# A change to a kernel

A Trainium2 kernel in raw Bass. Each change is traced through the code before it is run; then its result is given, and at the end why.

## The inputs

From the reference program:

~~~python
D_MODEL = 1024
BATCH = 1
SEQ = 512
DEPTH = 1
HGRN_EXPAND = 128
HGRN_WIDTH = D_MODEL
HGRN_HEADS = HGRN_WIDTH // HGRN_EXPAND
HGRN_HEAD_V = HGRN_WIDTH // HGRN_HEADS
HGRN_CHUNK = 16
POOL_WINDOWS = (2, 4, 8, 16)
POOL_GROUPS = len(POOL_WINDOWS)
POOL_WIDTH = D_MODEL
POOL_GROUP_DIM = POOL_WIDTH // POOL_GROUPS
D_FF = 4 * D_MODEL
IN_COLS = 4 * HGRN_WIDTH + POOL_WIDTH + 2 * D_MODEL
DEEPNORM_ALPHA = (2.0 * DEPTH) ** 0.25
DEEPNORM_BETA = (8.0 * DEPTH) ** -0.25
LN_EPS = 1e-5
RMS_EPS = 1e-6
DEPTH_2 = 2
HEAD_DIM = 64
FOX_HEADS = 8
RET_HEADS = 8
FOX_WIDTH = FOX_HEADS * HEAD_DIM
RET_WIDTH = RET_HEADS * HEAD_DIM
EVEN_MIX_WIDTH = FOX_WIDTH + RET_WIDTH
FOX_Q_BLOCK = 128
RET_CHUNK = 128
EVEN_SIZES = (FOX_WIDTH, FOX_WIDTH, FOX_WIDTH, FOX_HEADS, RET_WIDTH, RET_WIDTH, RET_WIDTH, EVEN_MIX_WIDTH)
EVEN_IN = sum(EVEN_SIZES)
EVEN_SPLITS = tuple(int(v) for v in np.cumsum(EVEN_SIZES)[:-1])
NSA_HEADS = 16
NSA_KV_GROUPS = 4
N_BRANCH = 3
CMP_BLOCK = 32
def setup_inputs(seed=0):
    out = dict(first_inputs(seed))
    for name, value in second_inputs(seed + 1).items():
        if name != "x":
            out[name + "_2"] = value
    return out
def setup_inputs(seed=0):
    import zlib
    import numpy as np
    out = dict(_drawn_inputs(seed))
    spreads = {}
    factors = {'lb_logits': 5.079,
     'hgrn_norm_g': 6.294,
     'pool_scale': 3.667,
     'even_b_f_2': 41.875,
     'even_gn_g_2': 2.906,
     'odd_norm_g_2': 3.447,
     'odd_b_gate_2': 7.003,
     'odd_pe_k_2': 8.0,
     'odd_pe_v_2': 3.591}
    for name, (base, spread) in spreads.items():
        noise = np.random.default_rng([zlib.crc32(name.encode()), seed]).standard_normal(out[name].shape)
        drawn = base * np.exp(spread * noise) if base else spread * noise
        out[name] = __import__('jax').numpy.asarray(drawn.astype(out[name].dtype))
    for name, factor in factors.items():
        out[name] = (out[name] * factor).astype(out[name].dtype)
    return out
~~~

## The kernel

This version passes the check below. Parts that the changes do not touch are left out, as marked.

~~~python
from contextlib import ExitStack
import numpy as np
import concourse.bass as bass
from concourse import mybir
F32 = mybir.dt.float32
U32 = mybir.dt.uint32
F16 = mybir.dt.float16
BF16 = mybir.dt.bfloat16
ALU = mybir.AluOpType
ACT = mybir.ActivationFunctionType
AX_X = mybir.AxisListType.X
RMAX = bass.bass_isa.ReduceOp.max
P = 128
SEQ = 512
DM = 1024
TT = SEQ // P
KC = DM // P
SLOTW = 256
# ... lines 19 to 22 left out
LEAST = 2.0 ** -100
HEADS_H = 8
CH = 16
D_FF = 4 * DM
HD = 64
# ... lines 28 to 33 stand in the diff
ALPHA = 2.0 ** 0.25
BIG = 1e30
def bf16_bits(x):
    u = np.ascontiguousarray(x, np.float32).view(np.uint32).astype(np.uint64)
    return ((u + 0x7FFF + ((u >> 16) & 1)) >> 16).astype(np.uint16)
# ... lines 39 to 42 left out
def constants():
    p = np.arange(P)
    c = {}
    c["ident"] = np.eye(P, dtype=np.float32)
    c["ones"] = np.ones((P, P), np.float32)
    c["half_mean"] = np.kron(np.eye(2), np.full((HD, HD), 1.0 / HD)).astype(np.float32)
# ... lines 49 to 70 left out
    tok = (np.arange(TT)[None, :] * P + p[:, None])[:, :, None]
# ... lines 72 to 85 left out
    both = np.stack([up, dn])
# ... lines 87 to 92 left out
    return bass.AP(tensor=x.tensor, offset=x.offset + first, ap=[list(x.ap[0]), [step, TT], [1, width]])
def slopes():
    return [float(np.float32(2.0 ** (-8.0 * (h + 1) / NH))) for h in range(NH)]
def build(nc, a, out):
# ... lines 97 to 99 left out
    with ctx:
# ... lines 101 to 107 left out
        slab = [sb(f"slab{i}", [P, 8, SEQ]) for i in range(6)]
        side = sb("side", [P, 18, SEQ])
        res = side[:, 0:8, :].rearrange("p (t h) n -> p t (h n)", t=TT)
        scr = sb("scr", [P, 6, SEQ])
        ident = sb("ident", [P, P])
# ... lines 113 to 125 left out
        bgate = sb("bgate", [P, 48])
        gates = sb("gates", [P, TT, 48])
# ... lines 128 to 136 left out
        hbias = sb("hbias", [P, 4])
        bank = ctx.enter_context(nc.psum_tensor("bank", [P, 8, SEQ], F32))
        ps = [bank[:, i, :] for i in range(8)]
        SA, SB = ps[0:4], ps[4:8]
        block = ctx.enter_context(nc.Block())
        stream = []
        PAIRED = {"o1", "dn3", "oe", "oo"}
        def cols(w, c0, n=SLOTW):
            return w[:, c0:c0 + n].rearrange("(k p) n -> p k n", p=P)
        def add(key, w, c0, n, tiles=2):
            for i, c in enumerate(range(0, n, SLOTW)):
                m = min(SLOTW, n - c)
                last = 15 if key in PAIRED and i == 2 else tiles * (i + 1)
# ... lines 150 to 162 left out
        MLP = [("up", 0), ("up", 1), ("dn", 0), ("up", 2), ("dn", 1), ("up", 3), ("dn", 2), ("dn", 3)]
# ... lines 164 to 173 left out
        add("qr", W, 1544, 512)
        add("kr", W, 2056, 512)
        add("vr", W, 2568, 512, 4)
        add("ze", W, 3080, 1024)
        add("oe", a["even_w_out_2"][0], 0, 1024, 4)
# ... lines 179 to 191 stand in the diff
        add("oo", a["odd_w_out_2"][0], 0, 1024, 4)
        SPLIT = {"pool", "gb", "f", "q", "v", "og", "ga", "wa", "up0", "up1", "up2", "up3", "dn0", "dn1", "dn2", "dn3", "qf", "kf", "vf", "fl", "qr",
                 "kr", "vr", "ze", "kc", "vc", "ks", "kw", "vs", "vw", "gl", "qo", "zo"}
        split_slots = [i for i, (key, *_) in enumerate(stream) if key in SPLIT]
        NSPLIT = len(split_slots)
# ... lines 197 to 218 left out
        def split_index(key, slot=0):
            return split_slots.index(slot_at(key, slot))
        def undo(key, slot):
            n = split_index(key, slot)
            return winv[:, n:n + 1]
        QSLOTS = {key: at for key, at in (("q", 0), ("qf", 4), ("qo", 6))}
        def undo_q(key, slot):
            c = QSLOTS[key] + slot
# ... lines 227 to 234 left out
        act_chain = sem("act_chain")
        dve_chain = sem("dve_chain")
        S = {}
        mm_done, act_read, dve_read = sem("mm_done"), sem("act_read"), sem("dve_read")
        mlp = [(f"{x}{b}", {"up": 8, "dn": 16}[x]) for x, b in MLP]
        counted = {}
# ... lines 241 to 255 stand in the diff
                counted[stage + kind] = (s, n)
                n += results
        def s_(name):
            if name in counted:
                return counted[name][0]
            if name not in S:
                S[name] = sem(name)
            return S[name]
        def n_(name, n):
            return n + (counted[name][1] if name in counted else 0)
        def counter():
            counts = {}
            def own(s):
                counts[s] = counts.get(s, 0) + 1
                return counts[s]
# ... lines 271 to 298 left out
        xhalves = halves(xT[:, :, :])
        ghalves = halves(gateT[:, :, :])
        def hidden(b):
            x = slab[2 * (b % 2)][:, :, :]
            high = slab[4][:, 4 * (b % 2):4 * (b % 2) + 4, :].rearrange("p k n -> p (k n)").bitcast(F16)
            return x, (high.rearrange("p (k n) -> p k n", k=8), halves(x)[0])
        vtok = bytok(vslab)
        prob = slab[0]
        normed = bytok(slab[5])
        pads = side[:, 8:18, :].rearrange("p a n -> p (a n)")
        PADW = SEQ + CH
        vpad = [pads[:, i * PADW:(i + 1) * PADW] for i in (0, 1)]
        wpad = [pads[:, i * PADW:(i + 1) * PADW] for i in (2, 3)]
        frow = [side[0:8, 11 + i, :] for i in range(5)]
        sel = side[:, 16, :].rearrange("p (m n) -> p m n", n=P)
        a2 = [slab[2][:, 0:4, :], slab[2][:, 4:8, :]]
        kdup = [slab[3][:, 0:4, :], slab[3][:, 4:8, :]]
        kcmp = vtok[:, 0, 512:512 + NG * NC]
# ... lines 317 to 323 stand in the diff
        slope_row = side[:, 9, 256:SEQ].bitcast(BF16)
        w2 = [side[:, 10, 128 * i:128 * i + 128].rearrange("p (k n) -> p k n", k=2) for i in (0, 1)]
        petab = [side[:, 10, 256 + 16 * i:272 + 16 * i] for i in (0, 1)]
        def pcmp(h):
            r = h // 8 * 32
            return slab[2][r:r + NC, h % 8, :]
        SLOPE = slopes()
        class Att:
# ... lines 332 to 334 left out
            def q(self, h, t):
                r = h % 2 * HD
                return slab[0][r:r + HD, h // 2, t * P:(t + 1) * P]
# ... lines 338 to 345 left out
            def bias(self, m, e, n):
# ... lines 347 to 352 left out
        FOX, NSA = Att("fox", 8, 1), Att("nsa", NH, 2)
        SCORE_SLOTS, PROB_SLOTS, TURNED_SLOTS = 2, 4, 4
        TURN_LAG, VALUE_LAG = 3, 4
        TPB = ps[4:6]
# ... lines 357 to 359 left out
        def probs(i, e, w):
            slot = 2 * (i % PROB_SLOTS) + e
# ... lines 362 to 370 left out
        def _(sp):
            for t in range(TT):
                sp.dma_start(res[:, t, :], a["x"][0, t * P:(t + 1) * P, :]).then_inc(x_in[t], 16)
                if t == 0:
                    sp.dma_start(ident[:, :], cd["ident"]).then_inc(ident_in, 16)
            for i, (_, src, n, _) in enumerate(stream):
                if i >= NSLOT:
                    key, _, _, results = stream[i - NSLOT]
                    sp.wait_ge(s_(key + "_mm"), n_(key + "_mm", results))
                sp.dma_start(wring[:, i % NSLOT, :, 0:n], src).then_inc(w_in[i % NSLOT], 16)
        @block.gpsimd
        def _(pool):
            def load_gain(name):
                dst, src = gain[name]
# ... lines 385 to 387 left out
            for n in range(NSPLIT):
# ... lines 389 to 401 left out
                if n == split_index("up0", 3):
# ... lines 403 to 407 left out
                    pool.dma_start(slab[3][:, :, :], cd["decay"].rearrange("p (l n) -> p l n", l=8)).then_inc(s_("decay_in"), 16)
                    pool.dma_start(sel, cd["sel"].rearrange("p (l n) -> p l n", l=4)).then_inc(s_("decay_in"), 16)
                if n == split_index("kc"):
                    pool.wait_ge(s_("fox_pv"), len(FOX.steps))
                    load_gain("rms_o")
                    pool.dma_start(side[:, 8, :].bitcast(U32), cd["pick"]).then_inc(s_("nsa_in"), 16)
                    pool.dma_start(side[:, 9, 256:SEQ].bitcast(U32), cd["slope_row"]).then_inc(s_("nsa_in"), 16)
                    pool.dma_start(cdist, cd["cdist"]).then_inc(s_("nsa_in"), 16)
                    pool.dma_start(cmask, cd["cmask"]).then_inc(s_("nsa_in"), 16)
                    for i, x in enumerate("kv"):
                        pool.dma_start(w2[i], a[f"odd_w{x}2_2"][0].rearrange("(k p) n -> p k n", p=P)).then_inc(s_("nsa_in"), 16)
                        for o in range(2):
                            pool.dma_start(petab[i][HD * o:HD * o + HD, :],
                                           a[f"odd_pe_{x}_2"][0].rearrange("(k l) d -> l d k", l=2)[o],
                                           allow_slow_non_contiguous=True).then_inc(s_("nsa_in"), 16)
# ... lines 423 to 430 left out
        NSA_IN = 10 * 16
# ... lines 432 to 435 left out
        def _(pe):
            at = [0]
            def slot(key):
                i = at[0]
                assert stream[i][0] == key, (stream[i][0], key)
                at[0] += 1
                if key in SPLIT:
                    n = split_slots.index(i)
                    pe.wait_ge(s_("w_low"), n + 1)
                    return whigh[:, n % NHIGH, :, :], low_of(i)
                pe.wait_ge(w_in[i % NSLOT], 16 * (i // NSLOT + 1))
                return wring[:, i % NSLOT, :, :]
            def feat_tile(name, w, wcol, src, bank, width=P):
                (wh, wl), (xh, xl) = w, src
                for k in range(KC):
                    pe.matmul(bank, wh[:, k, wcol:wcol + width], xh[:, k, :], start=k == 0, stop=False)
# ... lines 452 to 458 stand in the diff
                        for n in range(4):
                            if chunks[0] > 0 and n == 0:
                                pe.wait_ge(*late)
                            (wh, wl), ww, bank = w[n // 2], slice(n % 2 * P, n % 2 * P + P), banks[n][:, :]
                            for k in chunks:
                                pe.matmul(bank, wh[:, k, ww], xh[:, k, :], start=k == 0, stop=False)
                                pe.matmul(bank, wh[:, k, ww], xl[:, k, :], start=False, stop=False)
                                mm = pe.matmul(bank, wl[:, k, ww], xh[:, k, :], start=False, stop=k == KC - 1)
                            if chunks[0] > 0:
                                mm.then_inc(s_(name + "_mm"), 1)
                    first = 4
                for n in range(first, nm):
                    if n >= 4:
# ... lines 472 to 477 stand in the diff
                for k in range(KC):
                    if name in SPLIT:
                        (wh, wl), (xh, xl) = w, src
                        width = bank.shape[-1]
                        pe.matmul(bank, xh[:, k, tt], wh[:, k, 0:width], start=k == 0, stop=False)
                        pe.matmul(bank, xh[:, k, tt], wl[:, k, 0:width], start=False, stop=False)
                        mm = pe.matmul(bank, xl[:, k, tt], wh[:, k, 0:width], start=False, stop=k == KC - 1)
                    else:
                        mm = pe.matmul(bank, src[:, k, tt], w[:, k, :], start=k == 0, stop=k == KC - 1)
                mm.then_inc(s_(name + "_mm"), 1)
            def tok(name, nslots, src, banks, width=SLOTW, late=None, nlate=1, between=None):
                if late:
                    w = slot(name)
                    for chunks in (range(KC - nlate), range(KC - nlate, KC)):
                        for t in range(TT):
                            if between and chunks[0] == 0 and t == 1:
                                between()
                            if chunks[0] > 0 and t == 0:
                                pe.wait_ge(*late)
                            for k in chunks:
                                mm = pe.matmul(banks[t][:, 0:width], src[:, k, t * P:(t + 1) * P], w[:, k, :],
                                               start=k == 0, stop=k == KC - 1)
                            if chunks[0] > 0:
                                mm.then_inc(s_(name + "_mm"), 1)
                for s in range(1 if late else 0, nslots):
                    w = slot(name)
                    for t in range(TT):
# ... lines 505 to 510 stand in the diff
                    n = 2 * t + h
                    if n >= len(banks):
                        pe.wait_ge(s_(name + "_ev"), n_(name + "_ev", n - 3))
                    for j in range(4):
                        mm = pe.transpose(banks[n % len(banks)][:, j * P:(j + 1) * P],
                                          src[:, t, (4 * h + j) * P:(4 * h + j + 1) * P], ident[:, :])
                    mm.then_inc(s_(name + "_mm"), 1)
            def tok_and_norm(name, src, banks, norm, nsrc, nbanks, lag, key, fbanks, late, nlate=1, between=None):
                tok(name, 2, src, banks, late=late, nlate=nlate, between=between)
                w2, w3 = slot(name), slot(name)
                for t in range(TT):
                    for s, w in enumerate((w2, w3)):
                        n = 8 + 2 * t + s
                        pe.wait_ge(s_(name + "_ev"), n_(name + "_ev", n - 3))
# ... lines 525 to 533 left out
                pe.wait_ge(s_(name + "_ev"), n_(name + "_ev", 16))
                pe.wait_ge(s_(norm + "_ev"), n_(norm + "_ev", 6))
                wh, wl = slot(key)
                xh, xl = xhalves
                for part in (slice(0, 3 * P), slice(3 * P, SEQ)):
                    if part.start > 0:
                        pe.wait_ge(s_(norm + "_y"), TT)
                        turn_tile(norm, nsrc, nbanks, TT - 1)
                        pe.wait_ge(s_(norm + "_ev"), n_(norm + "_ev", 8))
                    for m in range(2):
                        for k in range(KC):
# ... lines 545 to 547 left out
                            mm = pe.matmul(bank, wl[:, k, ww], xh[:, k, part], start=False, stop=k == KC - 1)
                        if part.start > 0:
                            mm.then_inc(s_(key + "_mm"), 1)
            def hgrn_scores(h):
                b = h % 2
                K = [side[:, 9 * b + i, :] for i in range(5)]
                Q = [qT[:, h, :]] + [side[:, 9 * b + 5 + i, :] for i in range(4)]
                for i in range(6):
# ... lines 556 to 564 left out
                    if i < 4:
                        kk, qq = (kT[:, h, :], Q[0]) if i == 0 else (K[i - 1], Q[i - 1])
                        for j in range(TT):
                            mm = pe.matmul(bank[:, j * P:(j + 1) * P], kk[:, j * P:(j + 1) * P],
                                           qq[:, j * P:(j + 1) * P], start=True, stop=True)
                    elif i == 4:
                        pe.matmul(bank[:, 0:P], K[3][:, 0:P], Q[3][:, P:2 * P], start=True, stop=True)
                        pe.matmul(bank[:, P:3 * P], K[4][:, 0:P], Q[4][:, 2 * P:4 * P], start=True, stop=True)
                        mm = pe.matmul(bank[:, 3 * P:4 * P], K[3][:, 2 * P:3 * P], Q[3][:, 3 * P:4 * P],
                                       start=True, stop=True)
                    else:
                        mm = pe.matmul(bank[:, 0:2 * P], K[4][:, P:2 * P], Q[4][:, 2 * P:4 * P], start=True, stop=True)
# ... lines 577 to 591 left out
            def attention(A):
                n, steps, N = A.name, A.steps, len(A.steps)
                for i in range(N + VALUE_LAG):
                    if i < N:
# ... lines 596 to 606 left out
                        for e in range(2):
                            mm = pe.matmul(scores(i, e)[:, 0:w], A.q(2 * m + e, t), A.k(2 * m + e, b, w), start=False, stop=True)
                        mm.then_inc(s_(n + "_sc"), 1)
                    if TURN_LAG <= i < N + TURN_LAG:
                        s = i - TURN_LAG
                        t = steps[s][2]
                        for e in range(2):
# ... lines 614 to 616 left out
                            for j in range(t + 1):
                                mm = pe.transpose(TPB[e][:, j * P:(j + 1) * P], probs(s, e, SEQ)[:, j * P:(j + 1) * P], ident[:, :])
                            mm.then_inc(s_(n + f"_tp{e}"), 1)
                    if i >= VALUE_LAG:
# ... lines 621 to 631 left out
                        for j in range(t + 1):
                            for e in range(2):
                                mm = pe.matmul(ob[e][:, t * P:(t + 1) * P], A.v(2 * m + e, b, j), turned_probs(s, e)[:, j * P:(j + 1) * P],
                                               start=n == "fox" and t == TT - 1 and j == 0, stop=True,
                                               skip_group_check=True)
                        mm.then_inc(s_(n + "_pv"), 1)
            def retention():
                def values(h):
# ... lines 640 to 643 left out
                    for j in range(TT):
                        mm = pe.matmul(SB[m % 2][r:r + HD, j * P:], vtok[:, j, 512 + h * HD:512 + (h + 1) * HD],
                                       pT(h)[:, j, j * P:], start=j == 0, stop=j == TT - 1)
                    mm.then_inc(s_("rt_pv"), 1)
# ... lines 648 to 657 left out
                for h in range(9):
                    if h < 8:
                        m, r = h // 2, h % 2 * HD
                        for j in range(TT):
# ... lines 662 to 664 left out
                            pe.matmul(SA[j][:, j * P:], slab[1][r:r + HD, 4 + m, j * P:(j + 1) * P],
                                      slab[1][r:r + HD, m, j * P:], start=True, stop=True).then_inc(s_("rt_sc"), 1)
                    if h % 2 == 1 and h >= 3:
                        means((h - 3) // 2)
                    if h >= 1:
                        values(h - 1)
                    if h % 2 == 1 and h >= 3:
# ... lines 672 to 704 stand in the diff
                    if g < NG:
                        if g >= 2:
                            pe.wait_ge(s_("cs_ev"), 4 * (g - 1))
                        for hg in range(4):
                            h = 4 * g + hg
                            r = h % 2 * HD
                            for t in range(TT):
                                c = (hg // 2 * TT + t) * NC
                                mm = pe.matmul(SA[2 * (g % 2) + hg % 2][:, c:c + NC], NSA.q(h, t), kcmp[r:r + HD, g * NC:(g + 1) * NC],
                                               start=True, stop=True)
                        mm.then_inc(s_("cs_mm"), 1)
                    if g >= 1:
                        pe.wait_ge(s_("cs_p"), g)
                        for hg in range(4):
# ... lines 719 to 721 left out
                            for t in range(TT):
                                c = (hg * TT + t) * NC
                                mm = pe.transpose(SB[n % 4][0:NC, t * P:(t + 1) * P], csc[(g - 1) % 2][:, c:c + NC], ident[:, :])
                            mm.then_inc(s_("ct_mm"), 1)
# ... lines 726 to 737 left out
            for m in range(8):
# ... lines 739 to 741 left out
                for k in range(2):
                    mm = pe.matmul(SB[m % 4][:, :], w[:, m // 2 * 2 + k, m % 2 * P:(m % 2 + 1) * P],
                                   pooledT[:, m // 2 * 2 + k, :], start=k == 0, stop=k == 1)
                mm.then_inc(s_("wp_mm"), 1)
# ... lines 746 to 778 left out
            for i, (kind, b) in enumerate(MLP):
                banks = (SA, SB)[i % 2]
                if i >= 2:
                    before, bb = MLP[i - 2]
                    pe.wait_ge(s_(f"{before}{bb}_ev"), n_(f"{before}{bb}_ev", 8 if before == "up" else 16))
# ... lines 784 to 800 left out
            feat("kr", 4, xhalves, SA)
            pe.wait_ge(s_("qr_ev"), n_("qr_ev", 4))
            tok("vr", 2, xhalves, SB)
            pe.wait_ge(s_("kr_ev"), n_("kr_ev", 4))
            feat("ze", 8, xhalves, SA)
# ... lines 806 to 808 left out
            pe.wait_ge(s_("decay_in"), 32)
            attention(FOX)
            pe.wait_ge(s_("fox_y"), 4)
            last_variances = retention()
            pe.wait_ge(s_("rt_ea"), 32)
# ... lines 814 to 832 stand in the diff
            compressed_attention()
            pe.wait_ge(s_("ct_ev"), 16)
            pe.wait_ge(s_("ks_ev"), n_("ks_ev", 2))
            pe.wait_ge(s_("kw_ev"), n_("kw_ev", 2))
            attention(NSA)
            pe.wait_ge(s_("nsa_y"), 7)
            tok_and_norm("oo", slab[1], SA, None, None, None, 0, None, None, (s_("nsa_y"), 8))
            assert at[0] == len(stream)
        @block.scalar
        def _(act):
            own = counter()
            def ev(name, n, dst, func=ACT.Copy, bank=None, **kw):
                act.wait_ge(s_(name + "_mm"), n_(name + "_mm", n + 1))
                act.activation(dst, bank, func, **kw).then_inc(s_(name + "_ev"), 1)
                act.wait_ge(s_(name + "_ev"), own(s_(name + "_ev")))
            def root(name, kind, t):
# ... lines 849 to 851 left out
                act.activation(stat[:, t, c:c + 1], stat[:, t, c:c + 1], ACT.Sqrt, bias=eps[:, e:e + 1],
                               scale=sc).then_inc(s_(name + "_r"), 1)
# ... lines 854 to 876 left out
            def turned(name, banks, t):
                c = INPUTS.index(name)
                act.wait_ge(s_("x_scale"), c + 1)
                for h in range(2):
                    n = 2 * t + h
                    act.wait_ge(s_(name + "_mm"), n_(name + "_mm", n + 1))
                    act.activation(xhalves[0][:, 4 * h:4 * h + 4, t * P:(t + 1) * P],
                                   banks[n % len(banks)][:, :].rearrange("p (j n) -> p j n", j=4), ACT.Copy,
                                   scale=xsc[:, c:c + 1]).then_inc(s_("x_high"), 1)
            split_before = set()
            def high(i):
                if i < len(stream) and stream[i][0] in SPLIT and i not in split_before:
                    split_before.add(i)
                    n, m = split_slots.index(i), stream[i][2]
                    if n >= NHIGH:
                        key, _, _, results = stream[split_slots[n - NHIGH]]
                        act.wait_ge(s_(key + "_mm"), n_(key + "_mm", results))
                    act.wait_ge(s_("w_scale"), n + 1)
                    act.activation(whigh[:, n % NHIGH, :, 0:m], wring[:, i % NSLOT, :, 0:m], ACT.Copy,
                                   scale=wsc[:, n:n + 1]).then_inc(s_("w_high"), 1)
            def period(key, slot=0):
                high(slot_at(key, slot) + 1)
# ... lines 899 to 1073 left out
            act.activation(side[HD:HD + 8, 15, :], side[0:8, 15, :], ACT.Copy).then_inc(s_("frow_both"), 1)
            for m in range(8):
# ... lines 1076 to 1080 left out
                act.activation(scr[:, m % 2, :], SA[m % 4][:, :], ACT.Sigmoid, scale=undo("ze", m // 2)).then_inc(s_("ze_sg"), 1)
                act.wait_ge(s_("ze_sg"), own(s_("ze_sg")))
            def attention(A):
                n, steps, N = A.name, A.steps, len(A.steps)
                for i in range(N + TURN_LAG):
                    if i >= TURN_LAG:
# ... lines 1087 to 1090 left out
                        for e in range(2):
                            act.wait_ge(s_(n + f"_tp{e}"), s + 1)
                            act.activation(turned_probs(s, e)[:, 0:w], TPB[e][:, 0:w], ACT.Copy).then_inc(s_(n + f"_te{e}"), 1)
# ... lines 1094 to 1103 left out
            def pair(m):
# ... lines 1105 to 1108 left out
                act.activation(scr[:, 0, :], SB[m % 2][:, :], ACT.Copy).then_inc(s_("rt_oc"), 1)
                act.wait_ge(s_("rt_oc"), own(s_("rt_oc")))
            def pair_stats(m):
# ... lines 1112 to 1119 left out
                act.activation(scr[:, 3, :], SB[3][:, :], ACT.Sqrt, bias=eps[:, 2:3]).then_inc(s_("rt_rs"), 1)
            for h in range(8):
                for j in range(TT):
# ... lines 1123 to 1125 left out
                    act.activation(pT(h)[:, j, j * P:], SA[j][:, j * P:], ACT.Copy).then_inc(s_("rt_ea"), 1)
                    act.wait_ge(s_("rt_ea"), own(s_("rt_ea")))
                if h % 2 == 0 and h >= 2:
                    pair(h // 2 - 1)
                if h % 2 == 1 and h >= 3:
                    pair_stats((h - 3) // 2)
# ... lines 1132 to 1138 stand in the diff
                    bank = (SA, SB)[x][m]
                    for o in range(2):
                        r = slice(o * HD, o * HD + HD)
                        act.activation(a2[x][0:HD, 2 * m + o, :], bank[r, :], ACT.Copy, scale=undo(name, 0)[r, :])
# ... lines 1143 to 1169 stand in the diff
                    for o in range(2):
                        r = slice(o * HD, o * HD + HD)
                        act.activation(kdup[x][0:HD, 2 * m + o, :], (SA, SB)[x][m][r, :], ACT.Copy, scale=undo(name, 0)[r, :])
# ... lines 1173 to 1191 stand in the diff
                act.wait_ge(s_("zo_mm"), n_("zo_mm", m + 1))
                if m >= 2:
                    act.wait_ge(s_("zo_ev"), n_("zo_ev", m - 1))
                act.activation(scr[:, m % 2, :], SA[m % 4][:, :], ACT.Sigmoid, scale=undo("zo", m // 2)).then_inc(s_("zo_sg"), 1)
                act.wait_ge(s_("zo_sg"), own(s_("zo_sg")))
            for g in range(NG + 1):
                if g < NG:
                    act.wait_ge(s_("cs_d"), g + 1)
                    act.activation(csc[g % 2], csc[g % 2], ACT.Exp, scale=-1.0).then_inc(s_("cs_e"), 1)
                    act.wait_ge(s_("cs_e"), own(s_("cs_e")))
                if g >= 1:
                    for hg in range(4):
                        n = 4 * (g - 1) + hg
                        act.wait_ge(s_("ct_mm"), n + 1)
                        act.activation(pcmp(n), SB[n % 4][0:NC, :], ACT.Copy).then_inc(s_("ct_ev"), 1)
# ... lines 1207 to 1210 left out
        def _(dve):
# ... lines 1212 to 1244 left out
            def measure(i):
                if i < len(stream) and stream[i][0] in SPLIT and i not in measured:
# ... lines 1247 to 1255 left out
                    last = scale_of(wexp[:, c], wsc[:, c], winv[:, c], xinv[:, x:x + 1])
# ... lines 1257 to 1269 left out
            def before(key, slot=0):
                low(slot_at(key, slot) + 1)
            def after(key, slot=0):
                measure(slot_at(key, slot) + 2)
# ... lines 1274 to 1475 left out
            def hgrn_levels(h):
                b = h % 2
                K = [side[:, 9 * b + i, :] for i in range(5)]
                Q = [qT[:, h, :]] + [side[:, 9 * b + 5 + i, :] for i in range(4)]
# ... lines 1480 to 1634 left out
            def silu(name, dst):
                for m in range(8):
# ... lines 1637 to 1639 left out
                    dve.scalar_tensor_tensor(dst[:, m, :], SA[m % 4][:, :], undo(name, m // 2), scr[:, m % 2, :], ALU.mult,
                                             ALU.mult).then_inc(s_(name + "_ev"), 1)
# ... lines 1642 to 1644 left out
            def attention(A):
                n, steps, N = A.name, A.steps, len(A.steps)
                per = TT * A.branches
                for i in range(N + VALUE_LAG + 1):
# ... lines 1649 to 1653 left out
                    if 1 <= i < N + 1:
# ... lines 1655 to 1659 left out
                        for e in range(2):
                            pr, h = probs(s, e, (t + 1) * P), 2 * m + e
                            if n == "fox":
                                ins = dve.tensor_scalar(pr, pr, pair_stat(trec, s, e), None, ALU.mult)
                            else:
                                ins = dve.tensor_scalar(pr, pr, pair_stat(trec, s, e), gates[:, t, 3 * h + 1 + b:3 * h + 2 + b],
                                                        ALU.mult, ALU.mult)
                            ins.then_inc(s_(n + "_pn"), 1)
                    if i >= VALUE_LAG + 1 and (i - VALUE_LAG - 1) % per == per - 1:
                        pair_out(A, (i - VALUE_LAG - 1) // per)
            def pair_out(A, m):
# ... lines 1671 to 1673 left out
                dve.tensor_tensor(A.y(m), ob[:, :], slab[5][:, m, :], ALU.mult).then_inc(s_(n + "_y"), 1)
                dve.wait_ge(s_(n + "_y"), own(s_(n + "_y")))
            def retention_out(m):
# ... lines 1677 to 1680 left out
                dve.scalar_tensor_tensor(scr[:, 4, :], scr[:, 1, :], gng[:, m:m + 1], slab[5][:, 4 + m, :], ALU.mult,
                                         ALU.mult).then_inc(dve_chain, 1)
                dve.wait_ge(dve_chain, own(dve_chain))
                dve.tensor_tensor(slab[2][:, 4 + m, :], scr[:, 4, :], scr[:, 3, :], ALU.mult).then_inc(s_("yr"), 1)
# ... lines 1685 to 1688 left out
                    dve.tensor_tensor(pT(h)[:, j, j * P:(j + 1) * P], pT(h)[:, j, j * P:(j + 1) * P], tril[:, :], ALU.mult)\
                        .then_inc(s_("rt_ed"), 1)
                    dve.wait_ge(s_("rt_ed"), own(s_("rt_ed")))
                if h % 2 == 1 and h >= 3:
                    retention_out((h - 3) // 2)
# ... lines 1694 to 1727 stand in the diff
                if g >= 2:
                    dve.wait_ge(s_("ct_mm"), 4 * (g - 1))
                dve.wait_ge(s_("cs_mm"), g + 1)
                for hg in range(4):
                    c = slice(hg * TT * NC, (hg + 1) * TT * NC)
                    dve.scalar_tensor_tensor(csc[b][:, c], cdist, SLOPE[4 * g + hg],
                                             SA[2 * b + hg % 2][:, hg // 2 * TT * NC:(hg // 2 + 1) * TT * NC], ALU.mult, ALU.add)\
# ... lines 1735 to 1740 left out
                dve.tensor_tensor(x3, x3, mn.unsqueeze(2).to_broadcast([P, 16, NC]), ALU.subtract).then_inc(s_("cs_d"), 1)
# ... lines 1742 to 1750 left out
                dve.tensor_tensor(x3, x3, rc.unsqueeze(2).to_broadcast([P, 16, NC]), ALU.mult).then_inc(dve_chain, 1)
                dve.wait_ge(dve_chain, own(dve_chain))
                x4 = csc[b].rearrange("p (h n) -> p h n", h=4)
                dve.tensor_tensor(x4, x4, cmask.unsqueeze(1).to_broadcast([P, 4, TT * NC]), ALU.mult).then_inc(s_("cs_p"), 1)
# ... lines 1755 to 1779 left out
~~~

## The check

Each version is built for the chip and then run in the instruction-level simulator with its race detector on. The run must end, and the outputs must be finite and agree with the reference within bounds. A version can fail by a data race, a semaphore race, a deadlock, NaN or inf, wrong values, a read of memory that it has not written, or a refusal by the build. The simulator fills memory that was never written with NaN and refuses most reads of bytes that still belong to an earlier tile.

## Change 1, to the kernel above

~~~diff
--- before.py
+++ after.py
@@ -28,6 +28,7 @@
 NH = 16
 NG = 4
 NC = 31
+CMP_HIDDEN = 256
 LN_EPS = 1e-5
 RMS_EPS = 1e-6
 GN_EPS = 1e-5
@@ -179,13 +180,17 @@
         W = a["odd_w_in_2"][0]
         add("kc", W, 1024, 256)
         add("vc", W, 1280, 256)
-        for x in "kv":
-            for i in range(2):
-                stream.append(("c" + x, a[f"odd_w{x}1_2"][0][1024 * i:1024 * i + 1024, :].rearrange("(k p) n -> p k n", p=P), SLOTW, i + 1))
+        def first_layer(x, i):
+            rows = a[f"odd_w{x}1_2"][0][1024 * i:1024 * i + 1024, :]
+            stream.append((f"c{x}{i}", rows.rearrange("(k p) n -> p k n", p=P), SLOTW, 1))
         add("ks", W, 1536, 256)
+        first_layer("k", 0)
         add("kw", W, 2048, 256)
+        first_layer("k", 1)
         add("vs", W, 1792, 256, 4)
+        first_layer("v", 0)
         add("vw", W, 2304, 256, 4)
+        first_layer("v", 1)
         add("gl", W, 2560, 48, 4)
         add("qo", W, 0, 1024)
         add("zo", W, 2608, 1024)
@@ -241,15 +246,15 @@
         for s, kind, stages in (
             (mm_done, "_mm", [("tr0", 8), ("pool", 8), ("gb", 8), ("f", 8), ("wp", 8), ("q", 8), ("v", 16), ("wa", 8), ("o1", 16), *mlp, ("qf", 4), ("kf", 4),
                               ("vf", 8), ("fl", 1), ("qr", 4), ("kr", 4), ("vr", 8), ("ze", 8), ("oe", 16),
-                              ("kc", 2), ("vc", 2), ("ck", 2), ("cv", 2), ("cmp", 2), ("ks", 2), ("kw", 2), ("vs", 4),
-                              ("vw", 4), ("gl", 4), ("qo", 8), ("zo", 8), ("oo", 16)]),
+                              ("kc", 2), ("vc", 2), ("ks", 2), ("ck0", 1), ("kw", 2), ("ck1", 1), ("vs", 4), ("cv0", 1),
+                              ("vw", 4), ("cv1", 1), ("gl", 4), ("qo", 8), ("zo", 8), ("oo", 16)]),
             (act_read, "_ev", [("pool", 8), ("gb", 8), ("f", 8), ("v", 16),
                                *[x for x in mlp if x[0][0] == "u"], ("qf", 4), ("kf", 4), ("vf", 8), ("fl", 1),
-                               ("vr", 8), ("kc", 2), ("vc", 2), ("cmp", 2), ("ks", 2), ("kw", 2), ("vs", 4),
+                               ("vr", 8), ("kc", 2), ("vc", 2), ("ks", 2), ("kw", 2), ("vs", 4),
                                ("vw", 4), ("qo", 8)]),
             (dve_read, "_ev", [("tr0", 8), ("wp", 8), ("q", 8), ("wa", 8), ("o1", 16),
                                *[x for x in mlp if x[0][0] == "d"], ("qr", 4),
-                               ("kr", 4), ("ze", 8), ("oe", 16), ("gl", 4), ("zo", 8), ("oo", 16)]),
+                               ("kr", 4), ("ze", 8), ("oe", 16), ("gl", 1), ("zo", 8), ("oo", 16)]),
         ):
             n = 0
             for stage, results in stages:
@@ -317,7 +322,14 @@
         vcmp = [vtok[r:r + NC, 0, 640:896] for r in (0, 32)]
         hid = [vtok[:, 1, 512 + 256 * i:512 + 256 * i + 2 * NG * NC].rearrange("p (m n) -> p m n", m=2) for i in (0, 1)]
         csc = [vtok[:, 2 + i, 512:512 + 16 * NC] for i in (0, 1)]
-        hsig = side[:, 11:13, :].rearrange("p a n -> p (a n)")
+        hsig = [side[0:NG * NC, 11, 256 * i:256 * i + 256] for i in (0, 1)]
+        htok = [side[0:NG * NC, 13, 256 * i:256 * i + 256] for i in (0, 1)]
+        blocks = [slab[1][:, 4 * i:4 * i + 4, :].rearrange("p a n -> p (a n)")[:, 0:16 * NG * NC] for i in (0, 1)]
+        VBANKS = [[SB[2], SB[3], SA[0], SA[1]], SB]
+        def hidden_of(x):
+            return SA[2 + x][0:NG * NC, 0:CMP_HIDDEN]
+        def hidden_turned(x):
+            return SA[2 + x][:, 256:256 + 2 * NG * NC]
         pick = side[:, 8, :].bitcast(BF16).rearrange("p (m n) -> p m n", n=P)
         cdist = side[:, 9, 0:TT * NC]
         cmask = side[:, 9, P:P + TT * NC]
@@ -452,7 +464,7 @@
                     pe.matmul(bank, wh[:, k, wcol:wcol + width], xl[:, k, :], start=False, stop=False)
                     mm = pe.matmul(bank, wl[:, k, wcol:wcol + width], xh[:, k, :], start=False, stop=k == KC - 1)
                 mm.then_inc(s_(name + "_mm"), 1)
-            def feat(name, nm, src, banks, first=0, late=None, nlate=1):
+            def feat(name, nm, src, banks, first=0, late=None, nlate=1, before=None):
                 if late:
                     (xh, xl), w = src, [slot(name), slot(name)]
                     for chunks in (range(KC - nlate), range(KC - nlate, KC)):
@@ -472,6 +484,8 @@
                         pe.wait_ge(s_(name + "_ev"), n_(name + "_ev", n - 3))
                     if n % 2 == 0:
                         w = slot(name)
+                    if before and n in before:
+                        before[n]()
                     feat_tile(name, w, n % 2 * P, src, banks[n % len(banks)][:, :])
             def tok_tile(name, w, t, src, bank):
                 tt = slice(t * P, (t + 1) * P)
@@ -505,6 +519,8 @@
                         n = s * TT + t
                         if n >= 4:
                             pe.wait_ge(s_(name + "_ev"), n_(name + "_ev", n - 3))
+                        if between and not late and n == 2:
+                            between()
                         tok_tile(name, w, t, src, banks[n % 4][:, 0:width])
             def turn_tile(name, src, banks, t):
                 for h in range(2):
@@ -672,33 +688,35 @@
                         variances((h - 3) // 2)
                 means(3)
                 return lambda: variances(3)
-            def compress():
-                pe.wait_ge(s_("nsa_in"), NSA_IN)
-                for x, name in enumerate(("ck", "cv")):
-                    banks = (SA, SB)[x]
-                    pe.wait_ge(s_(("kc_ev", "vc_ev")[x]), n_(("kc_ev", "vc_ev")[x], 2))
-                    for i in range(2):
-                        w = slot(name)
-                        for k in range(KC):
-                            c = KC * i + k
-                            blocks = a2[x][:, :, 2 * c:2 * c + 16 * (NC - 1) + 1:16]
-                            for m in range(2):
-                                wt = w[:, k, m * P:(m + 1) * P]
-                                pe.matmul(banks[m][:, 0:NG * NC].rearrange("p (g n) -> p g n", g=NG), wt, blocks,
-                                          start=c == 0, stop=c == 15)
-                                mm = pe.matmul(banks[2 + m][:, 0:1], wt, petab[x][:, c:c + 1], start=c == 0, stop=c == 15)
-                        mm.then_inc(s_(name + "_mm"), 1)
-                pe.wait_ge(s_("hid_k"), 2)
-                for o in range(2):
-                    for m in range(2):
-                        mm = pe.matmul(SA[2][o * HD:o * HD + HD, 0:NG * NC], w2[0][:, m, :], hid[0][:, m, :],
-                                       start=m == 0, stop=m == 1)
-                mm.then_inc(s_("cmp_mm"), 1)
-                pe.wait_ge(s_("hid_v"), 2)
-                for g in range(NG):
-                    for m in range(2):
-                        mm = pe.matmul(SB[2][0:NC, g * HD:(g + 1) * HD], hid[1][:, m, g * NC:(g + 1) * NC], w2[1][:, m, :],
-                                       start=m == 0, stop=m == 1)
+            def first_layer(x, i):
+                w = slot(("ck", "cv")[x] + str(i))
+                if i == 0:
+                    pe.wait_ge(s_("blocks"), 2 * x + 2)
+                for k in range(KC):
+                    c = KC * i + k
+                    mm = pe.matmul(hidden_of(x), blocks[x][:, c * NG * NC:(c + 1) * NG * NC], w[:, k, :],
+                                   start=c == 0, stop=c == 15)
+                mm.then_inc(s_(f"c{'kv'[x]}{i}_mm"), 1)
+            def turn_hidden(x):
+                pe.wait_ge(s_("hid_tok"), x + 1)
+                for m in range(2):
+                    mm = pe.transpose(hidden_turned(x)[:, m * NG * NC:(m + 1) * NG * NC], htok[x][:, m * P:(m + 1) * P],
+                                      ident[0:NG * NC, 0:NG * NC])
+                mm.then_inc(s_("cmp_t"), 1)
+            def second_layer(x):
+                if x == 0:
+                    pe.wait_ge(s_("nsa_in"), NSA_IN)
+                pe.wait_ge(s_("hid_there"), x + 1)
+                if x == 0:
+                    for o in range(2):
+                        for m in range(2):
+                            mm = pe.matmul(SA[2][o * HD:o * HD + HD, 0:NG * NC], w2[0][:, m, :], hid[0][:, m, :],
+                                           start=m == 0, stop=m == 1)
+                else:
+                    for g in range(NG):
+                        for m in range(2):
+                            mm = pe.matmul(SA[3][0:NC, g * HD:(g + 1) * HD], hid[1][:, m, g * NC:(g + 1) * NC], w2[1][:, m, :],
+                                           start=m == 0, stop=m == 1)
                 mm.then_inc(s_("cmp_mm"), 1)
             def compressed_attention():
                 for g in range(NG + 1):
@@ -814,19 +832,26 @@
             pe.wait_ge(s_("yr"), 2)
             tok_and_norm("oe", slab[2], SA, "rms_o", normed, SB, 1, "kc", SA, (s_("yr"), 4), nlate=2, between=last_variances)
             feat("vc", 2, xhalves, SB)
-            compress()
-            pe.wait_ge(s_("cmp_ev"), n_("cmp_ev", 2))
+            pe.wait_ge(s_("kc_ev"), n_("kc_ev", 2))
             feat("ks", 2, xhalves, SA)
+            first_layer(0, 0)
+            pe.wait_ge(s_("vc_ev"), n_("vc_ev", 2))
             feat("kw", 2, xhalves, SB)
+            first_layer(0, 1)
             pe.wait_ge(s_("ks_ev"), n_("ks_ev", 2))
-            tok("vs", 1, xhalves, SA)
+            tok("vs", 1, xhalves, VBANKS[0], between=lambda: turn_hidden(0))
+            second_layer(0)
+            first_layer(1, 0)
             pe.wait_ge(s_("kw_ev"), n_("kw_ev", 2))
-            tok("vw", 1, xhalves, SB)
             pe.wait_ge(s_("vs_ev"), n_("vs_ev", 4))
-            tok("gl", 1, xhalves, SA, width=48)
+            tok("vw", 1, xhalves, VBANKS[1])
+            first_layer(1, 1)
+            tok("gl", 1, xhalves, [SA[0][:, P * t:P * t + P] for t in range(TT)], width=48)
+            turn_hidden(1)
             pe.wait_ge(s_("vw_ev"), n_("vw_ev", 4))
-            feat("qo", 8, xhalves, SB)
-            pe.wait_ge(s_("gl_ev"), n_("gl_ev", 4))
+            feat("qo", 8, xhalves, SB, before={1: lambda: second_layer(1)})
+            pe.wait_ge(s_("cmp_ev"), 2)
+            pe.wait_ge(s_("gl_ev"), n_("gl_ev", 1))
             feat("zo", 8, xhalves, SA)
             pe.wait_ge(s_("qo_ev"), n_("qo_ev", 8))
             pe.wait_ge(s_("zo_ev"), n_("zo_ev", 8))
@@ -1132,7 +1157,7 @@
             pair(3)
             pair_stats(3)
             norms(None, "rms_o", SB, "kc", x="oe_x")
-            for x, name in enumerate(("kc", "vc")):
+            def block_rows(x, name):
                 period(name)
                 for m in range(2):
                     act.wait_ge(s_(name + "_mm"), n_(name + "_mm", m + 1))
@@ -1143,27 +1168,7 @@
                         ins = act.activation(a2[x][HD:P, 2 * m + o, 0:SEQ - 1], bank[r, 1:SEQ], ACT.Copy, scale=undo(name, 0)[r, :])
                     ins.then_inc(s_(name + "_ev"), 1)
                     act.wait_ge(s_(name + "_ev"), own(s_(name + "_ev")))
-            for x in range(2):
-                if x == 1:
-                    period("cv", 1)
-                act.wait_ge(s_(("ck_mm", "cv_mm")[x]), n_(("ck_mm", "cv_mm")[x], 2))
-                for m in range(2):
-                    c = 2 * x + m
-                    banks = (SA, SB)[x]
-                    act.activation(hbias[:, c:c + 1], banks[2 + m][:, 0:1], ACT.Copy).then_inc(act_chain, 1)
-                    act.wait_ge(act_chain, own(act_chain))
-                    act.activation(hsig[:, 128 * c:128 * c + NG * NC], banks[m][:, 0:NG * NC], ACT.Sigmoid,
-                                   bias=hbias[:, c:c + 1]).then_inc(s_("hid_sg"), 1)
-                    act.wait_ge(s_("hid_sg"), own(s_("hid_sg")))
-            act.wait_ge(s_("cmp_mm"), n_("cmp_mm", 1))
-            act.activation(kcmp, SA[2][:, 0:NG * NC], ACT.Copy).then_inc(s_("cmp_ev"), 1)
-            act.wait_ge(s_("cmp_ev"), own(s_("cmp_ev")))
-            act.wait_ge(s_("cmp_mm"), n_("cmp_mm", 2))
-            for half in vcmp:
-                ins = act.activation(half, SB[2][0:NC, 0:256], ACT.Copy)
-            ins.then_inc(s_("cmp_ev"), 1)
-            act.wait_ge(s_("cmp_ev"), own(s_("cmp_ev")))
-            for x, name in enumerate(("ks", "kw")):
+            def keys_twice(x, name):
                 period(name)
                 for m in range(2):
                     act.wait_ge(s_(name + "_mm"), n_(name + "_mm", m + 1))
@@ -1173,19 +1178,51 @@
                         ins = act.activation(kdup[x][HD:P, 2 * m + o, :], (SA, SB)[x][m][r, :], ACT.Copy, scale=undo(name, 0)[r, :])
                     ins.then_inc(s_(name + "_ev"), 1)
                     act.wait_ge(s_(name + "_ev"), own(s_(name + "_ev")))
-            for x, name in enumerate(("vs", "vw")):
-                period(name)
-                for t in range(TT):
-                    ev(name, t, vtok[:, t, x * 256:x * 256 + 256], bank=(SA, SB)[x][t][:, 0:256], scale=undo(name, 0))
+            def hidden_sigmoid(x):
+                last = "c" + "kv"[x] + "1_mm"
+                act.wait_ge(s_(last), n_(last, 1))
+                act.activation(hsig[x], hidden_of(x), ACT.Sigmoid).then_inc(s_("hid_sg"), 1)
+                act.wait_ge(s_("hid_sg"), own(s_("hid_sg")))
+            def hidden_copy(x):
+                act.wait_ge(s_("cmp_t"), x + 1)
+                act.activation(hid[x].rearrange("p m n -> p (m n)"), hidden_turned(x), ACT.Copy).then_inc(s_("hid_there"), 1)
+                act.wait_ge(s_("hid_there"), own(s_("hid_there")))
+            block_rows(0, "kc")
+            block_rows(1, "vc")
+            keys_twice(0, "ks")
+            period("ck0")
+            keys_twice(1, "kw")
+            period("ck1")
+            hidden_sigmoid(0)
+            period("vs")
+            for t in range(TT):
+                ev("vs", t, vtok[:, t, 0:256], bank=VBANKS[0][t][:, 0:256], scale=undo("vs", 0))
+                if t == 1:
+                    hidden_copy(0)
+            act.wait_ge(s_("cmp_mm"), 1)
+            act.activation(kcmp, SA[2][:, 0:NG * NC], ACT.Copy).then_inc(s_("cmp_ev"), 1)
+            act.wait_ge(s_("cmp_ev"), own(s_("cmp_ev")))
+            period("cv0")
+            period("vw")
+            for t in range(TT):
+                ev("vw", t, vtok[:, t, 256:512], bank=VBANKS[1][t][:, 0:256], scale=undo("vw", 0))
+            period("cv1")
+            hidden_sigmoid(1)
             period("gl")
+            hidden_copy(1)
             for m in range(8):
                 if m % 2 == 0:
                     period("qo", m // 2)
                 ev("qo", m, slab[0][:, m, :], bank=SB[m % 4][:, :], scale=undo_q("qo", m // 2))
-            for t in range(TT):
-                act.wait_ge(s_("gl_ev"), n_("gl_ev", t + 1))
-                act.activation(gates[:, t, :], gates[:, t, :], ACT.Sigmoid).then_inc(s_("gate"), 1)
-                act.wait_ge(s_("gate"), own(s_("gate")))
+                if m == 1:
+                    act.wait_ge(s_("cmp_mm"), 2)
+                    for half in vcmp:
+                        ins = act.activation(half, SA[3][0:NC, 0:256], ACT.Copy)
+                    ins.then_inc(s_("cmp_ev"), 1)
+                    act.wait_ge(s_("cmp_ev"), own(s_("cmp_ev")))
+            act.wait_ge(s_("gl_ev"), n_("gl_ev", 1))
+            act.activation(gates[:, :, :], gates[:, :, :], ACT.Sigmoid).then_inc(s_("gate"), 1)
+            act.wait_ge(s_("gate"), own(s_("gate")))
             for m in range(8):
                 if m % 2 == 0:
                     period("zo", m // 2)
@@ -1694,34 +1731,45 @@
             norm_bound("rms_o")
             retention_out(3)
             add_and_norm("oe", SA, 1.0, None, "rms_o", normed, SB, "kc")
-            for key, slots in (("kc", 1), ("vc", 1), ("ck", 2)):
-                for i in range(slots):
-                    before(key, i)
-                    after(key, i)
-            for x in range(2):
-                before("cv", x)
-                after("cv", x)
+            def add_positions(x, name):
                 for m in range(2):
-                    c = 2 * x + m
-                    dve.wait_ge(s_("hid_sg"), c + 1)
-                    dve.scalar_tensor_tensor(hid[x][:, m, :], (SA, SB)[x][m][:, 0:NG * NC], hbias[:, c:c + 1],
-                                             hsig[:, 128 * c:128 * c + NG * NC], ALU.add, ALU.mult).then_inc(s_(("hid_k", "hid_v")[x]), 1)
-                    dve.wait_ge(s_(("hid_k", "hid_v")[x]), own(s_(("hid_k", "hid_v")[x])))
-            for key, slots in (("ks", 1), ("kw", 1), ("vs", 1), ("vw", 1)):
-                for i in range(slots):
-                    before(key, i)
-                    after(key, i)
+                    g = slice(2 * m, 2 * m + 2)
+                    dve.wait_ge(s_(name + "_ev"), n_(name + "_ev", m + 1))
+                    rows = a2[x][:, g, :]
+                    taken = bass.AP(tensor=rows.tensor, offset=rows.offset, ap=[list(rows.ap[0]), [2, 16], [SEQ, 2], [16, NC]])
+                    pe_of = petab[x]
+                    spread = bass.AP(tensor=pe_of.tensor, offset=pe_of.offset, ap=[list(pe_of.ap[0]), [1, 16], [0, 2], [0, NC]])
+                    made = blocks[x].rearrange("p (c g n) -> p c g n", c=16, g=NG)[:, :, g, :]
+                    dve.tensor_tensor(made, taken, spread, ALU.add).then_inc(s_("blocks"), 1)
+            def hidden_silu(x):
+                dve.wait_ge(s_("hid_sg"), x + 1)
+                dve.tensor_tensor(htok[x], hidden_of(x), hsig[x], ALU.mult).then_inc(s_("hid_tok"), 1)
+            dve.wait_ge(s_("nsa_in"), NSA_IN)
+            before("kc")
+            add_positions(0, "kc")
+            after("kc")
+            before("vc")
+            add_positions(1, "vc")
+            after("vc")
+            for key in ("ks", "ck0", "kw", "ck1"):
+                before(key)
+                after(key)
+            hidden_silu(0)
+            for key in ("vs", "cv0", "vw", "cv1"):
+                before(key)
+                after(key)
+            hidden_silu(1)
             before("gl")
-            for t in range(TT):
-                dve.wait_ge(s_("gl_mm"), n_("gl_mm", t + 1))
-                dve.scalar_tensor_tensor(gates[:, t, :], SA[t][:, 0:48], undo("gl", 0), bgate[:, :], ALU.mult, ALU.add).then_inc(s_("gl_ev"), 1)
-                dve.wait_ge(s_("gl_ev"), own(s_("gl_ev")))
+            dve.wait_ge(s_("gl_mm"), n_("gl_mm", 4))
+            dve.scalar_tensor_tensor(gates[:, :, :], SA[0].rearrange("p (t n) -> p t n", t=TT)[:, :, 0:48], undo("gl", 0),
+                                     bgate[:, :].unsqueeze(1).to_broadcast([P, TT, 48]), ALU.mult, ALU.add).then_inc(s_("gl_ev"), 1)
+            dve.wait_ge(s_("gl_ev"), own(s_("gl_ev")))
             after("gl")
             for i in range(4):
                 before("qo", i)
                 after("qo", i)
             silu("zo", slab[5])
-            dve.wait_ge(s_("gate"), TT)
+            dve.wait_ge(s_("gate"), 1)
             for g in range(NG):
                 b = g % 2
                 x3 = csc[b].rearrange("p (a n) -> p a n", n=NC)
~~~

### Trace

1. Hunks in order.
- `CMP_HIDDEN = 256` is new.
- The stream becomes kc, vc, ks, ck0, kw, ck1, vs, cv0, vw, cv1, gl, qo, zo.
- The `counted` tables follow that order: `cmp` leaves both, and `gl` has 1 `_ev`.
- `hsig` (side 11), `htok` (side 13), `blocks` (slab[1]), `VBANKS`, `hidden_of` and `hidden_turned` (SA[2], SA[3]) are defined.
- `feat` gains `before`; `tok` gains a call at n == 2.
- PE: `compress` is split into `first_layer`, `turn_hidden` and `second_layer`, and the call sequence is new.
- ACT: key, value, hidden and gate work is reordered, with one gate sigmoid.
- DVE: `add_positions`, `hidden_silu` and a single gate instruction; `gate` is waited at 1.

2. Stream order against PE calls. After vc, PE takes ks, ck0, kw, ck1, vs, cv0, vw, cv1, gl, qo, zo. The `assert stream[i][0] == key` holds for each. `_mm` stages are ks 2, ck0 1, kw 2, ck1 1, vs 4, cv0 1, vw 4, cv1 1, gl 4, and each call increments exactly that many. The stream's results field for ck0 is 1, so SP's ring wait matches. `cmp_mm` and `cmp_t` fall outside `counted`, so they do not disturb `mm_done`.

3. `_ev` counts. ACT increments kc 2, vc 2, ks 2, kw 2, vs 4, vw 4, qo 8 in table order. `cmp_ev` is now its own semaphore, raised to 1 by kcmp and 2 by vcmp; PE waits 2. On DVE, gl makes one increment with one `own`, so zo starts from the right base. `gate` is raised once and waited at 1. The counts agree.

4. Do split weights still get measured and lowered, with plain slots in between? `after(key)` measures slot+2: kc→ks, vc→ck0 (skipped), ks→kw, kw→vs, vs→vw, vw→gl, cv1→qo0, gl→qo1. `before(key)` lowers slot+1: vc→ks, ck0→kw, ck1→vs, cv0→vw, cv1→gl, gl→qo0. ACT's `period` covers vc→ks, ck0→kw, ck1→vs, cv0→vw, cv1→gl, gl→qo0. Every split slot gets all three, each measured before its high and low. The bodies of `low` and the values of NHIGH and NSLOT are left out.

5. Cycle in the kc/vc part? DVE waits `nsa_in` 160: four tables, two w2 and four petab loads make ten DMAs. Pool issues them after `fox_pv`, which is already past. DVE then waits `kc_ev` 1 and 2, and measures ks. ACT's `block_rows(0)` needs only high(vc) and `kc_mm`, not ks. `block_rows(1)` waits for the scale of ks, which DVE produces after `add_positions(0)`. DVE then lowers ks, whose high ACT makes before any vc copy, and waits `vc_ev`. The chain advances.

6. `add_positions` addressing. `taken` is [2,16],[512,2],[16,31]; within one group the last index is 30 + 480 = 510. Rows HD:P are written over 0:SEQ-1, that is 0 to 510, so nothing unwritten is read. `spread` repeats petab column c, which holds position 2c+o, matching rows of half o. `made` covers groups 2m and 2m+1 of the (c g n) layout, 16·124 = 1984 of 2048 elements. Each operand has three free dimensions, in keeping with the 3-D patterns of the Trainium skill's page on DVE scalar operands. Both inputs start at partition 0. Each m waits for exactly its own two groups.

7. Is slab[1] free then? Its printed users are retention's scores and, later, the NSA output. Retention feeds `yr`, oe and kc_ev before this write; attention comes after both first layers. PE waits `blocks` 2 and 4, and DVE raises it to 2 and then 4.

8. Values. `first_layer` has lhsT [128,124], rhs [128,256] and output [124,256], 1 KiB in one bank. c = 8i+k matches rows 1024i+128k+p. Adding the position to the input equals adding the former bias. Sigmoid times value is the same SiLU. Rows are g·31+n. After the transpose, hid columns are also g·31+n, as `kcmp` and the V product expect.

9. Bank SA[2]. oe was drained by `oe_ev` 16 before kc. The ck0 group stays open while kw runs in SB[0] and SB[1], so no start clears its bits. ACT's sigmoid waits ck1_mm; DVE's product waits `hid_sg` 1 and has one PSUM input; PE's transposes wait `hid_tok` 1. They write columns 256 to 503, inside the bank. ACT copies after `cmp_t` 1. `second_layer(0)` waits `hid_there` 1 before rewriting columns 0:124. ACT reads kcmp after `cmp_mm` 1 while PE works in SA[3]. No two engines overlap here.

10. VBANKS[0] is SB2, SB3, SA0, SA1. Writes to SA0 and SA1 follow `ks_ev` 2. SB2 and SB3 were last used by the transposed norm, past at `_ev` 8. kw in SB0 and SB1 is untouched. vw waits both `kw_ev` 2 and `vs_ev` 4 before using SB. Then gl writes four 48-column slices of SA[0], drained by `vs_ev`. Each start clears bits only, and by the PSUM page the finished slices keep their data. DVE reads after all four (`gl_mm` 4), so the shared bank does not collide.

11. Bank SA[3]. cv0 and cv1 accumulate with no other write there. The sequence sigmoid, product, `hid_tok` 2, transpose, `hid_there` 2, second layer is the same. It runs before qo tile 1. ACT copies vcmp after qo m = 1, waiting `cmp_mm` 2, which PE raises before tile 1. zo waits `cmp_ev` 2 and `gl_ev` 1 before reusing SA.

12. Cycle around the vs turn? PE does vs tiles 0 and 1, then waits `hid_tok` 1. DVE lowered vs before `hidden_silu(0)`, and ACT's sigmoid needs only ck1. ACT does copies t = 0 and 1, then waits `cmp_t` 1, raised before tile 2. vw's high comes after `cmp_mm` 1, which needs no vw. At cv1, ACT raises gl's high before the sigmoid, and DVE lowers gl before `hidden_silu(1)`. At qo, tile 0 needs low(qo0), which ACT's `period("gl")` enables. high(qo1) needs DVE's `after("gl")`, which comes behind gl_mm and low(qo0). Everything progresses.

13. Operands. Transposing [124,128] uses ident[0:124,0:124]. The gate reads PSUM [P,4,48], scalar [P,1] and bgate broadcast. `hid[x]` flattens contiguously to 248. The side 11 and 13 rows were FOX rows, finished by then; `htok` and `hsig` are written before they are read. `between and not late` leaves the oe call at a single invocation.

14. Weighing. No fault follows from the printed lines. The riskiest new access is the reuse of SA[2] and SA[3] for product, transpose and second layer, closed by `pe.wait_ge(s_("hid_there"), x + 1)` together with the `hid_tok` wait. What remains uncertain is the omitted users of slab[1] and side 13. The forecast is a pass.

Verdict before the run: it passes the check (chance of passing: 86 in 100).

### Result

The version passed the check. It also gave the right result on a Trainium2 chip.

## Why change 1 passed

A near version failed with a data race:

~~~text
PsumBankConflict: PSUM bank conflict (core 0): DVE READ(bank) and the earlier PE WRITE(bank) both use PSUM bank 0, partitions 0-31, and nothing orders them: the earlier instruction is PE instruction #6638 and engine DVE is only synchronized with PE instructions through #6566.
Prior Instruction I-7800 :  PE Matmult out=[dt.float32@bank_set+384:[[4096, 128], [1, 48]]] in=[dt.float16@whigh_set+1792:[[6144, 128], [1, 48]], dt.float16@xT_set+8064:[[8192, 128], [1, 128]]] start_tensor_calc=False stop_tensor_calc=True tile_size=(128, 128) tile_position=(0, 0)  update:S[mm_done]++1
[cut]
~~~

From that version to this one (the hunks that bear on the fault; 4 others are left out):

~~~diff
--- before.py
+++ after.py
@@ -1762,8 +1761,8 @@
             hidden_silu(1)
             before("gl")
-            for t in range(TT):
-                dve.wait_ge(s_("gl_mm"), n_("gl_mm", t + 1))
-                dve.scalar_tensor_tensor(gates[:, t, :], SA[0][:, P * t:P * t + 48], undo("gl", 0), bgate[:, :], ALU.mult, ALU.add).then_inc(s_("gl_ev"), 1)
-                dve.wait_ge(s_("gl_ev"), own(s_("gl_ev")))
+            dve.wait_ge(s_("gl_mm"), n_("gl_mm", 4))
+            dve.scalar_tensor_tensor(gates[:, :, :], SA[0].rearrange("p (t n) -> p t n", t=TT)[:, :, 0:48], undo("gl", 0),
+                                     bgate[:, :].unsqueeze(1).to_broadcast([P, TT, 48]), ALU.mult, ALU.add).then_inc(s_("gl_ev"), 1)
+            dve.wait_ge(s_("gl_ev"), own(s_("gl_ev")))
             after("gl")
             for i in range(4):
~~~

The tightest place is the gate projection. PE writes all four token tiles into one bank, `[SA[0][:, P * t:P * t + P] for t in range(TT)]`, at columns 0, 128, 256 and 384. The DVE read is kept off that bank until the last tile is finished by `dve.wait_ge(s_("gl_mm"), n_("gl_mm", 4))`.

The near version waited `n_("gl_mm", t + 1)` and read one slice at a time. The columns were disjoint and each slice was complete, but the bank was still being written. The message shows it: the PE write is at `bank_set+384`, the slice of t = 3, with `stop_tensor_calc=True`, so it is that tile's last matmul. DVE was synchronized only through #6566, and 6638 − 6566 = 72 = 3 tiles × 24 matmuls. The reader is therefore likely the t = 0 read; the printed part of the message does not name its columns.

The deciding rule is in the message and in the Trainium skill's PSUM page: two engines must be ordered by bank and quadrant, not by address. That page also says disjoint columns of one bank collide on the chip. Packing four finished groups is sound, because each start clears bits and leaves data. The near version on a chip: not run.

The trace in hindsight. The forecast was right. Step 10 decided it: DVE reads "after all four (`gl_mm` 4), so the shared bank does not collide", the exact line the near version lacks. One false phrase, in step 9: "ACT reads kcmp after `cmp_mm` 1"; ACT reads `SA[2][:, 0:NG * NC]` and writes `kcmp`, and the ordering stated there still holds. The pass settles, for the simulator, the doubts left over omitted users of slab[1] and side 13; steps 7 and 13 rested partly on those left-out lines, and step 4 on the omitted body of `low`. Step 14 ranked SA[2] and SA[3] as riskiest, while the near run points at SA[0].

To carry over. When outputs that had a PSUM bank each are packed into column slices of one bank, check that no other engine reads any slice before the last matmul into that bank has finished, unless PE waits for that read before its next write there, as it does in SA[2] and SA[3]; the reader's wait per slice alone is not enough.
